# A change to a kernel

A Trainium2 kernel in Tile for eight cores. Each change is traced through the code before it is run; then its result is given, and at the end why.

## The inputs

From the reference program:

~~~python
D_MODEL = 2048
BATCH = 1
SEQ = 256
DEPTH = 1
CHUNK = 64
N_META = 16
LEFT_PAD = CHUNK - N_META
Q_BLOCK = 128
MLA_HEADS = 16
Q_LORA = 512
KV_LORA = 512
QK_NOPE = 128
QK_ROPE = 64
V_HEAD = 128
MLA_WIDTH = MLA_HEADS * V_HEAD
MLA_SCALE = (QK_NOPE + QK_ROPE) ** -0.5
RET_HEADS = 8
RET_DK = 256
RET_DV = 256
RET_WIDTH = RET_HEADS * RET_DV
ROPE_BASE = 10000.0
IN_SIZES = (Q_LORA, KV_LORA, QK_ROPE, RET_HEADS * RET_DK, RET_HEADS * RET_DK, RET_WIDTH, RET_WIDTH, D_MODEL, D_MODEL)
IN_WIDTH = sum(IN_SIZES)
N_GROUPS = 4
EXPERTS_PER_GROUP = 8
N_EXPERTS = N_GROUPS * EXPERTS_PER_GROUP
TOP_K = 2
D_FF_EXPERT = 512
MOE_BLOCK = 128
ALPHA = (2.0 * DEPTH) ** 0.25
BETA = (8.0 * DEPTH) ** -0.25
LN_EPS = 1e-5
kernel_name = 'hybrid_mla_retention_hmoe_deepnorm'
_drawn_inputs = setup_float32
def setup_float32(seed: int = 0) -> dict:
    key = jax.random.key(0)
    ks = jax.random.split(key, 24)
    f32 = jnp.float32
    def nrm(k, shape, scale):
        return jax.random.normal(k, shape, f32) * scale
    return {
        'x': nrm(ks[0], (BATCH, SEQ, D_MODEL), 1.0),
        'meta': nrm(ks[1], (N_META, D_MODEL), 1.0),
        'ln_in_g': 1.0 + nrm(ks[2], (D_MODEL,), 0.02),
        'ln_in_b': nrm(ks[3], (D_MODEL,), 0.02),
        'w_in': nrm(ks[4], (DEPTH, D_MODEL, IN_WIDTH), D_MODEL ** -0.5),
        'w_uq': nrm(ks[5], (DEPTH, Q_LORA, MLA_HEADS * (QK_NOPE + QK_ROPE)), Q_LORA ** -0.5),
        'w_ukv': nrm(ks[6], (DEPTH, KV_LORA, MLA_HEADS * (QK_NOPE + V_HEAD)), KV_LORA ** -0.5),
        'cq_g': 1.0 + nrm(ks[7], (DEPTH, Q_LORA), 0.02),
        'ckv_g': 1.0 + nrm(ks[8], (DEPTH, KV_LORA), 0.02),
        'ret_gn_g': 1.0 + nrm(ks[9], (DEPTH, RET_WIDTH), 0.02),
        'w_pa': nrm(ks[10], (DEPTH, MLA_WIDTH, D_MODEL), BETA * MLA_WIDTH ** -0.5),
        'w_pb': nrm(ks[11], (DEPTH, RET_WIDTH, D_MODEL), BETA * RET_WIDTH ** -0.5),
        'w_out': nrm(ks[12], (DEPTH, D_MODEL, D_MODEL), BETA * D_MODEL ** -0.5),
        'ln1_g': 1.0 + nrm(ks[13], (DEPTH, D_MODEL), 0.02),
        'ln1_b': nrm(ks[14], (DEPTH, D_MODEL), 0.02),
        'w_group': nrm(ks[15], (DEPTH, D_MODEL, N_GROUPS), D_MODEL ** -0.5),
        'b_group': nrm(ks[16], (DEPTH, N_GROUPS), 0.01),
        'w_expert': nrm(ks[17], (DEPTH, D_MODEL, N_EXPERTS), D_MODEL ** -0.5),
        'b_expert': nrm(ks[18], (DEPTH, N_EXPERTS), 0.01),
        'w1': nrm(ks[19], (DEPTH, N_EXPERTS, D_MODEL, D_FF_EXPERT), D_MODEL ** -0.5),
        'w3': nrm(ks[20], (DEPTH, N_EXPERTS, D_MODEL, D_FF_EXPERT), D_MODEL ** -0.5),
        'w2': nrm(ks[21], (DEPTH, N_EXPERTS, D_FF_EXPERT, D_MODEL), BETA * D_FF_EXPERT ** -0.5),
        'ln2_g': 1.0 + nrm(ks[22], (DEPTH, D_MODEL), 0.02),
        'ln2_b': nrm(ks[23], (DEPTH, D_MODEL), 0.02),
    }
def setup_float32(seed=0):
    import zlib
    import numpy as np
    out = dict(_drawn_inputs(seed))
    spreads = {}
    factors = {'w_uq': 2.671,
     'cq_g': 8.0,
     'ckv_g': 8.0,
     'ret_gn_g': 32.166,
     'b_expert': 16.603,
     'ln2_g': 22.495,
     'ln2_b': 22.981,
     'b_group': 40.806}
    for name, (base, spread) in spreads.items():
        noise = np.random.default_rng([zlib.crc32(name.encode()), seed]).standard_normal(out[name].shape)
        drawn = base * np.exp(spread * noise) if base else spread * noise
        out[name] = __import__('jax').numpy.asarray(drawn.astype(out[name].dtype))
    for name, factor in factors.items():
        out[name] = (out[name] * factor).astype(out[name].dtype)
    return out
def setup_inputs():
    return {k: jnp.asarray(v).astype(jnp.bfloat16) for k, v in setup_float32(0).items()}
~~~

## The kernel

This version passes the check below. Parts that the changes do not touch are left out, as marked.

~~~python
import numpy as np
import ml_dtypes
import concourse.bass as bass
import concourse.tile as tile
from concourse import mybir
from concourse.kernels.custom_comms.mesh import (
    tile_mesh_allgather_device,
    tile_mesh_alltoall_device,
)
F32 = mybir.dt.float32
BF16 = mybir.dt.bfloat16
H16 = mybir.dt.float16
U32 = mybir.dt.uint32
ALU = mybir.AluOpType
ACT = mybir.ActivationFunctionType
AX = mybir.AxisListType
NC = 8
GROUPS = [list(range(NC))]
D = 2048
KT = 16
NX = 256
NM = 16
NT = NX + NM
EPS = 1e-5
ALPHA = 2.0 ** 0.25
MLA_SCALE = 192.0 ** -0.5
CAP = 64
ROUND = CAP
ARENA = 36 * 1024 + 512 + 20 * 8192
DEPTH_Q = 4
PAYF = NT // 2 + 4
O_RQ = 1088
O_RK = O_RQ + 2048
O_RV = O_RK + 2048
O_RG = O_RV + 2048
O_GA = O_RG + 2048
O_GB = O_GA + 2048
def input_shard_spec():
    ax = ("core_a", "core_b", "hbm")
    return {
# ... lines 41 to 47 left out
        "w1": (None, ax, None, None),
        "w3": (None, ax, None, None),
        "w2": (None, ax, None, None),
    }
def _positions():
    pos = np.zeros(NT)
    pos[:NX] = NM + np.arange(NX)
    pos[NX:] = np.arange(NM)
    return pos
def _rope(dim):
    inv = 10000.0 ** (-np.arange(0, dim, 2, dtype=np.float64) / dim)
    ang = inv[:, None] * _positions()[None, :]
    return np.cos(ang), np.sin(ang)
def _consts():
# ... lines 62 to 67 left out
    e["blk"][:] = (q[:, None] == q[None, :]) / D
    e["ident"] = np.ascontiguousarray(np.eye(128).astype(np.float16)).view(np.float32)
    selk = np.zeros((24, 6, 128))
    for i in range(6):
        for p in range(128):
            selk[i * 4 + p % 4, i, p] = 1
    selk = selk.reshape(24, -1)
    cb, sb = _rope(256)
    rt = {"cosb": cb, "sinb": sb}
    ca, sa = _rope(64)
    rt["cosa"] = np.concatenate([ca] * 4, 0)
    rt["sina"] = np.concatenate([-sa, -sa, sa, sa], 0)
    ind = np.zeros((2, 128))
    ind[0, :64] = 1
# ... lines 82 to 85 left out
    for t in range(2):
        for j in range(2):
            mneg[j, t, :] = np.where(tok_chunk > 2 * t + j, -1e30, 0.0)
    bf["mneg"] = mneg.reshape(2, -1)
    pa = np.zeros((128, 128))
    pb = np.zeros((128, 128))
    for blk in range(4):
        for i in range(32):
            pa[(blk // 2) * 32 + i, blk * 32 + i] = 1
            pb[(1 - blk // 2) * 32 + i, blk * 32 + i] = 1
    hf["perma"], hf["permb"] = pa, pb
    hf["upper"] = np.triu(np.ones((128, 128)), 1) - 4096.0 * np.eye(128)
    band = np.zeros((128, 135))
    for p in range(128):
        band[p, 7 + 8 * (p % 16)] = 1
    hf["band"] = band
    f["iota"] = np.broadcast_to(np.where(np.arange(CAP) < ROUND, np.arange(CAP) - 4096.0, 1e6), (128, CAP))
    f["io32"] = np.broadcast_to(np.arange(32), (128, 32))
    f["grp32"] = np.broadcast_to(np.arange(32) // 8, (128, 32))
    hm = np.zeros((128, 2))
    for p in range(128):
        hm[p, (p // 32) % 2] = 1
    f["hmask"] = hm
    dec = np.zeros((8, 128, 2, NX))
    n = np.arange(NX)
    for h in range(8):
        g = 1.0 - 2.0 ** (-5.0 - h)
        d = n[None, :] - np.arange(128)[:, None]
        dec[h, :, 0, :] = np.where(d >= 0, g ** np.maximum(d, 0), 0.0) / 16.0
        dec[h, :NM, 1, :] = g ** (16 + n[None, :] - np.arange(NM)[:, None]) / 16.0
    return bf, hf, f, e, selk, dec.astype(np.float32), rt
def _pack(parts, dt):
    offs, cols, o = {}, [], 0
    for k, v in parts.items():
        offs[k] = (o, v.shape[1])
        cols.append(v)
        o += v.shape[1]
    return offs, np.ascontiguousarray(np.concatenate(cols, 1).astype(dt))
PLACED = {
    "selk": (0, 6.3, 1536), "lnr": (0, 6.3, 1024), "cfl": (0, 9, 520), "rt": (0, 5, 2176), "dec": (0, 3, 1024), "decm": (0, 3, 1024), "wr": (0, 8, 1280), "cb": (0, 5, 1344), "ch": (0, 17, 1038), "est": (0, 17, 768),
    "wre": (0, 3, 1024), "wrg": (0, 3, 128), "ones": (0, 9, 256),
    "lnv0": (0, 1, 1024), "lnv1": (0, 1, 1024), "lnv2": (6.3, 8, 1024), "lnv3": (6.3, 8, 1024), "lnv4": (6.3, 17, 1024), "lnv5": (6.3, 17, 1024),
    "xo": (0, 0, 1024), "xm": (0, 0, 1024), "l0h": (0, 0, 1024), "lmh": (0, 0, 1024), "l0hr": (0, 1, 1024), "lmhr": (0, 3, 512),
    "l0t1": (0, 1, 2048), "lmt1": (0, 0, 2048), "l1t1": (8, 9, 2048), "l2t1": (17, 17, 2048), "sqj": (0, 17, 1024),
    "hall": (0, 6, 8192), "payf": (1, 2, 560), "csq": (1, 1, 1088), "callf": (0, 4, 4480), "h0": (1, 8, 2048),
    "sd": (3, 3, 1536), "kvt": (4, 6, 3072), "qn": (4, 5, 1024), "qrh": (4, 5, 1024), "kn": (5, 5, 1088), "krw": (2, 2, 544), "kro": (2, 5, 544),
    "rot_rq": (2, 3, 1024), "rot_rk": (2, 3, 1088), "rvT": (2, 3, 1088), "rv": (2, 3, 1536), "gT": (3, 4, 2048), "wrp": (3, 4, 2048), "oT": (3, 6, 2048),
    "qr": (4, 5, 512), "prb0": (5, 6, 1088), "prb1": (5, 6, 1088), "gate_ga": (5, 6.6, 1024), "gate_gb": (6, 6.3, 1024), "m_pb": (6.3, 7, 2048), "m_pa": (6.6, 7, 2048),
    "pT0": (6, 6, 1536), "pT1": (6, 6, 1536), "mT": (6.6, 7, 1024), "oall1": (3, 6.3, 8192), "oall0": (4, 6.6, 8192),
    "part": (7, 8, 8192), "recv": (6, 8, 8192), "l1r": (8, 8, 2048), "h1b": (8, 9, 1024), "h1all": (7, 16, 8192), "hr": (8, 8, 1024), "h1": (8, 17, 2048),
    "P": (9, 9, 1024), "PW": (9, 9, 1024), "xT": (9, 14, 8192), "PWT": (9, 16, 1024), "Y": (12, 16, 8192), "part2": (9, 17, 8192), "recv2": (14, 17, 8192),
    "P2": (14.5, 14.5, 1024), "PW2": (14.5, 14.5, 1024), "PWT2": (14.5, 14.5, 1024), "xT2": (14.5, 14.5, 8192), "Y2": (14.5, 14.5, 8192),
    "x1_0": (14.5, 14.5, 8192), "x1_1": (14.5, 14.5, 8192), "x3_0": (14.5, 14.5, 8192), "x3_1": (14.5, 14.5, 8192),
    "x2_0_0": (14.5, 14.5, 8192), "x2_0_1": (14.5, 14.5, 8192), "x2_1_0": (14.5, 14.5, 8192), "x2_1_1": (14.5, 14.5, 8192),
    "l2r": (17, 17, 2048), "yo": (17, 17, 1024), "yall0": (16, 17, 4096), "yall1": (16, 17, 4096),
    "w_c": (0, 2.1, 8192), "w_rq": (0, 2, 8192), "w_rk": (0, 2.1, 8192), "w_rv": (0, 2.2, 8192), "w_rg": (0, 3, 8192), "w_lat": (0, 4, 8192), "w_ga": (0, 5, 8192), "w_gb": (0, 6, 8192),
    "w_pb": (0, 6.3, 8192), "w_pa": (0, 6.6, 8192), "w_o": (0, 7, 8192),
}
FIRST_EXPERT_STAGE = 2.2
STAGES = [0, 1, 2, 2.1, 2.2, 3, 4, 5, 6, 6.3, 6.6, 7, 8, 9, 10, 11, 12, 13, 14, 14.5, 15, 16, 17]
class Plan:
    def __init__(self, size):
        self.size, self.placed, self.base = size, {}, 0
    def find(self, n, p0, p1):
        busy = sorted((o, o + m) for o, m, q0, q1 in self.placed.values() if q0 <= p1 and p0 <= q1 and o + m > self.base)
        at = self.base
        for lo, hi in busy:
            if lo - at >= n:
                break
            at = max(at, hi)
        return at if at + n <= self.size else None
    def add(self, name, n, p0, p1):
        n = -(-n // 32) * 32
        at = self.find(n, p0, p1)
        assert at is not None, f"no room for {name}"
        self.placed[name] = (at, n, p0, p1)
    def close_small(self):
        self.base = max(o + m for o, m, _, _ in self.placed.values())
    def add_early(self, name, n, p0, p1):
        for p in [q for q in STAGES if p0 <= q <= p1]:
            if self.find(n, p, p1) is not None:
                self.add(name, n, p, p1)
                return p
        raise AssertionError(f"no room for {name}")
def kernel(tc, ins, outs):
    nc = tc.nc
    out = outs[0]
    cbf, chf, cf, ce, cselk, cdec, crt = _consts()
    obf, abf = _pack(cbf, ml_dtypes.bfloat16)
    ohf, ahf = _pack(chf, np.float16)
    of, af = _pack(cf, np.float32)
    ort, art = _pack(crt, np.float16)
    oe, ae = _pack(ce, np.float32)
    d_e = nc.inline_tensor(ae, "cst_e")
    d_sk = nc.inline_tensor(np.ascontiguousarray(cselk.astype(ml_dtypes.bfloat16)), "cst_sk")
    d_oh = nc.inline_tensor(np.ascontiguousarray(np.eye(8).astype(ml_dtypes.bfloat16)), "cst_oh")
# ... lines 182 to 187 left out
    with (
        tc.sbuf_pool(name="const", bufs=1) as cp,
        tc.sbuf_pool(name="act", bufs=1) as ap,
        tc.sbuf_pool(name="tmp", bufs=2) as tp,
        tc.sbuf_pool(name="tq", bufs=5) as tq,
        tc.sbuf_pool(name="arena", bufs=1) as ar,
        tc.psum_pool(name="ps", bufs=8) as pp,
    ):
        _n = [0]
        def psum(dt=F32):
            _n[0] += 1
            return pp.tile([128, 2048 // (4 if dt == F32 else 2)], dt, name=f"ps{_n[0]}", tag="ps")
        plan = Plan(ARENA)
        for nm, (p0, p1, n) in sorted(PLACED.items(), key=lambda kv: (kv[1][2] >= 8192, kv[1][0] - kv[1][1], -kv[1][2])):
            if n >= 8192 and not plan.base:
                plan.close_small()
            plan.add(nm, n, p0, p1)
        order = []
        for pr_ in range(2):
            for e in (2 * pr_, 2 * pr_ + 1):
                order += [(f"w{x}_{e}_{half}", 10 + e + pr_) for half in range(2) for x in (1, 3)]
            order += [(f"w2_{2 * pr_ + ee}_{half}", 12 + 3 * pr_) for half in range(2) for ee in range(2)]
        loads, stage = {}, FIRST_EXPERT_STAGE
        for nm, last in order:
            stage = plan.add_early(nm, 8192, stage, last)
            loads.setdefault(stage, []).append(nm)
        def A(shape, dt, name):
            if name not in plan.placed:
                return ap.tile(shape, dt, name=name)
            return ar.tile(shape, dt, name=name, offset=plan.placed[name][0])
        wexp = {}
        def start_stage(p):
            for nm in loads.get(p, ()):
                x, e, half = nm[1], int(nm[3]), int(nm[5])
                t = A([128, 4096], BF16, nm)
                if x == "2":
                    v = t[:].rearrange("p (f c) -> p f c", f=4)
                    wexp[nm] = v
                    if e % 2:
                        for c2 in range(2):
                            for ee in (e - 1, e):
                                src = ins["w2"][0, ee, :, half * 1024:(half + 1) * 1024].rearrange("(f p) c -> p f c", p=128)
                                for f in range(2):
                                    sl = (slice(None), slice(2 * f, 2 * f + 2), slice(c2 * 512, (c2 + 1) * 512))
                                    wdma(wexp[f"w2_{ee}_{half}"][sl], src[sl])
                else:
                    v = t[:].rearrange("p (k c) -> p k c", k=KT)
                    wload(v, ins["w" + x][0, e, :, half * 256:(half + 1) * 256].rearrange("(k p) c -> p k c", p=128))
                wexp[nm] = v
        _e = [0]
        def evac(out_ap, in_ap):
            _e[0] += 1
            if _e[0] % 2:
                nc.vector.tensor_copy(out_ap, in_ap)
            else:
                nc.scalar.copy(out_ap, in_ap)
        issued = []
        gate = []
        small = []
        def wdma(out_ap, in_ap):
            i = nc.sync.dma_start(out=out_ap, in_=in_ap)
            if len(issued) >= DEPTH_Q:
                tc.add_manual_dep(
                    i.ins, issued[-DEPTH_Q].ins.name,
                    mybir.DependencyInfo(mybir.DependencyClass.Sync, mybir.DependencyReason.DATA))
            while gate:
                tc.add_manual_dep(
                    i.ins, gate.pop().ins.name,
                    mybir.DependencyInfo(mybir.DependencyClass.Sync, mybir.DependencyReason.DATA))
            issued.append(i)
            if small:
                o, src = small.pop(0)
                nc.sync.dma_start(out=o, in_=src)
        def wload(t3, src):
            n = t3.shape[1]
            if n >= 4:
                for q in range(4):
                    sl = slice(q * n // 4, (q + 1) * n // 4)
                    wdma(t3[:, sl], src[:, sl])
            else:
                m = t3.shape[2] // 2
                for j in range(n):
                    for q in range(2):
                        sl = slice(q * m, (q + 1) * m)
                        wdma(t3[:, j, sl], src[:, j, sl])
        est = A([128, ae.shape[1]], F32, "est")
        blkm = est[:, oe["blk"][0]:oe["blk"][0] + 128]
        ident = est[:, oe["ident"][0]:oe["ident"][0] + 64].bitcast(H16)
        selk = A([24, 6, 128], BF16, "selk")
        lnr = A([24, 512], BF16, "lnr")
        lnames = ("ln_in_g", "ln_in_b", "ln1_g", "ln1_b", "ln2_g", "ln2_b")
        def lnload(eng, i):
            nm = lnames[i]
            v = ins[nm][:] if nm.startswith("ln_in") else ins[nm][0, :]
            eng.dma_start(out=lnr[i * 4:(i + 1) * 4], in_=v.rearrange("(c n) -> c n", c=4))
        xo = A([128, 512], BF16, "xo")
        nc.sync.dma_start(out=xo[:], in_=ins["x"][0].rearrange("i (c n) -> (i c) n", c=4))
        nc.scalar.dma_start(out=selk[:].rearrange("p i m -> p (i m)"), in_=d_sk[:, :])
        lnload(nc.scalar, 0)
        lnload(nc.scalar, 1)
        nc.sync.dma_start(out=est[:], in_=d_e[:, :])
        w_in = ins["w_in"]
        def win_cols(off, n):
            return w_in[0, :, bass.ds(off, n)].rearrange("(k p) c -> p k c", p=128)
        wc = A([128, 4096], BF16, "w_c")
        wc3 = wc[:].rearrange("p (k c) -> p k c", k=KT)
        pid = nc.sync.partition_id()
        wdma(wc3[:, :, 128:192], w_in[0, :, 1024:1088].rearrange("(k p) c -> p k c", p=128))
        wdma(wc3[:, :, 0:128], win_cols(pid * 128, 128))
        xm = A([64, 512], BF16, "xm")
        nc.scalar.dma_start(out=xm[:], in_=ins["meta"][:, :].rearrange("i (c n) -> (i c) n", c=4))
        vec8 = A([8, 128], BF16, "vec8")
        nc.sync.dma_start(out=vec8[0:4], in_=ins["cq_g"][0, :].rearrange("(k p) -> k p", p=128))
        nc.sync.dma_start(out=vec8[4:8], in_=ins["ckv_g"][0, :].rearrange("(k p) -> k p", p=128))
        oh = A([8, 1], BF16, "oh")
        nc.sync.dma_start(out=oh[:], in_=d_oh[bass.ds(pid, 1), :].rearrange("o p -> p o"))
        wmain = {}
        def load_main(nm, src):
            t = A([128, 4096], BF16, "w_" + nm)
            t3 = t[:].rearrange("p (k c) -> p k c", k=KT)
            wload(t3, src)
            wmain[nm] = t3
        def CB(k):
            if k == "ident":
                return ident
            if k in ohf:
                o, n = ohf[k]
                return ch[:, o:o + n]
            o, n = obf[k]
            return cb[:, o:o + n]
        def CF(k):
            if k in ort:
                o, n = ort[k]
                return rt[:, o:o + n]
            o, n = of[k]
            return cfl[:, o:o + n]
        nhalf = A([128, 1], F32, "nh")
        nc.vector.memset(nhalf[:], -0.5)
        onef = A([128, 1], F32, "onef")
        nc.vector.memset(onef[:], 1.0)
# ... lines 328 to 331 left out
        def rsqrt(ap_, n=1):
            nc.gpsimd.tensor_tensor(ap_, ap_, nhalf[0:ap_.shape[0], 0:1].broadcast_to([ap_.shape[0], n]), op=ALU.pow)
        epsr = A([1, 4], F32, "epsr")
        nc.vector.memset(epsr[:], 0.0)
# ... lines 336 to 340 left out
        def spread(i):
            p = psum()
            rows = 8 if i < 2 else 24
            nc.tensor.matmul(p[:], selk[0:rows, i, :], lnr[0:rows], start=True, stop=True)
            tl = A([128, 512], BF16, f"lnv{i}")
            nc.scalar.copy(tl[:], p[:])
            lnv.append(tl)
        def ln_tail(src, s2, n, nm, g, ei):
# ... lines 349 to 354 left out
            rs = A([128, 1], F32, nm + "rs")
            var = nc.vector.scalar_tensor_tensor(rs[0:n], mn[0:n, 0:1], mn[0:n, 2:3], mn[0:n, 1:2], op0=ALU.mult, op1=ALU.add)
            rsqrt(rs[0:n])
            t1 = A([128, 512], F32, nm + "t1")
            cen = nc.vector.scalar_tensor_tensor(t1[0:n], src, mn[0:n, 0:1], g, op0=ALU.subtract, op1=ALU.mult)
            tc.add_manual_dep(
                cen.ins, var.ins.name, mybir.DependencyInfo(mybir.DependencyClass.NoSync, mybir.DependencyReason.DATA))
            return t1, rs
        spread(0)
        spread(1)
        sqj = A([128, 512], H16, "sqj")
        def ln_in(src, n, nm, after=None):
            s2 = A([128, 2], F32, nm + "s2")
            red = nc.vector.tensor_reduce(s2[0:n, 0:1], src, axis=AX.X, op=ALU.add)
            if after is not None:
                tc.add_manual_dep(
                    red.ins, after.ins.name, mybir.DependencyInfo(mybir.DependencyClass.NoSync, mybir.DependencyReason.DATA))
            nc.scalar.activation(sqj[0:n], src, ACT.Square, accum_out=s2[0:n, 1:2])
            t1, rs = ln_tail(src, s2[0:n], n, nm, lnv[0][0:n], 0)
            h16 = A([128, 512], H16, nm + "h")
            hw = nc.vector.scalar_tensor_tensor(h16[0:n], t1[0:n], rs[0:n, 0:1], lnv[1][0:n], op0=ALU.mult, op1=ALU.add)
            hr = A([128, 4 * n], H16, nm + "hr")
            hr4 = hr[:].rearrange("p (j c i) -> p j i c", j=4, c=4)
            for b in range(2):
                pt = psum(H16)
                for j in range(2):
                    nc.tensor.transpose(pt[:, j * n:(j + 1) * n], h16[0:n, (2 * b + j) * 128:(2 * b + j + 1) * 128], ident[0:n, 0:n])
                pt4 = pt[:, 0:2 * n].rearrange("p (j i c) -> p j i c", j=2, c=4)
                ev = (nc.scalar.copy if b else nc.vector.tensor_copy)(hr4[:, 2 * b:2 * b + 2], pt4)
            return t1, rs, hr, ev, hw
        t1_0, rs_0, hr0, ev0, hw0 = ln_in(xo[:], 128, "l0")
        hallt = A([128, NC, 512], H16, "hall")
        tile_mesh_allgather_device(tc, hallt[:], hr0[:], "R p f -> S p R f", replica_groups=GROUPS)
        ch = A([128, ahf.shape[1]], H16, "ch")
        cfl = A([128, af.shape[1]], F32, "cfl")
        cb = A([2, abf.shape[1]], BF16, "cb")
        rt = A([128, art.shape[1]], H16, "rt")
        dec = A([128, NX], F32, "dec")
        decm = A([NM, NX], F32, "decm")
        gnr = A([2, 128], BF16, "gnr")
        wr = A([128, 4, 4, 40], BF16, "wr")
        nc.vector.memset(wr[:], 0.0)
        wrg = A([128, 4, 4, 4], BF16, "wrg")
        wre = A([128, 4, 4, 32], BF16, "wre")
        rb = A([1, 40], BF16, "rb")
        nc.vector.memset(rb[:], -1e30)
        nc.sync.dma_start(out=rt[:], in_=d_rt[:, :])
        nc.sync.dma_start(out=ch[:], in_=d_hf[:, :])
        small += [
            (cb[:], d_bf[:, :]),
            (dec[:], d_dec[bass.ds(pid, 1), :, :].rearrange("o p n -> p (o n)")),
            (decm[:], d_dm[bass.ds(pid, 1), :, :].rearrange("o p n -> p (o n)")),
            (gnr[:], ins["ret_gn_g"][0, :].rearrange("(j p) -> j p", j=2)),
            (cfl[:], d_f[:, :]),
            (wrg[:], ins["w_group"][0].rearrange("(c p j) e -> p c j e", c=4, j=4)),
            (wre[:], ins["w_expert"][0].rearrange("(c p j) e -> p c j e", c=4, j=4)),
            (rb[:, 0:4], ins["b_group"][0:1, :]),
            (rb[:, 8:40], ins["b_expert"][0:1, :]),
        ]
        small += [(lnr[i * 4:(i + 1) * 4], ins[lnames[i]][0, :].rearrange("(c n) -> c n", c=4)) for i in range(2, 6)]
        gate.append(ev0)
        load_main("rq", win_cols(pid * 256 + O_RQ, 256))
# ... lines 417 to 421 left out
        wukv = wlat[:, 1536:3584].rearrange("p (s c) -> p s c", s=4)
        wdma(wuq, ins["w_uq"][0].rearrange("(s p) c -> p s c", p=128))
        wdma(wukv, ins["w_ukv"][0].rearrange("(s p) c -> p s c", p=128))
        nc.gpsimd.tensor_copy(wr[:, :, :, 0:4], wrg[:])
        nc.gpsimd.tensor_copy(wr[:, :, :, 8:40], wre[:])
        load_main("ga", win_cols(pid * 256 + O_GA, 256))
        load_main("gb", win_cols(pid * 256 + O_GB, 256))
        for nm in ("pb", "pa"):
            load_main(nm, ins["w_" + nm][0].rearrange("(k p) c -> p k c", p=128))
        wo = A([128, 4096], BF16, "w_o")
        wo3 = wo[:].rearrange("p (j c) -> p j c", j=2)
        wload(wo3, ins["w_out"][0].rearrange("(j p) c -> p j c", p=128))
        _, _, hm, _, _ = ln_in(xm[:], 64, "lm", hw0)
        hv = hallt[:].rearrange("p r (j c i) -> p r j c i", j=4, c=4)
        hmv = hm[:].rearrange("p (j c i) -> p j c i", j=4, c=4)
        def hx(k):
            c, j = divmod(k, 4)
            return hv[:, :, j, c, :]
        def o3(p_ap):
            return p_ap.rearrange("p (r i) -> p r i", r=8)
        def projT(w3, c0, m, meta):
            px = psum()
            for k in range(KT):
                nc.tensor.matmul(o3(px[0:m, 0:NX]), w3[:, k, c0:c0 + m], hx(k), start=k == 0, stop=k == KT - 1)
            if not meta:
                return px, None
            pm = psum()
            for k in range(KT):
                nc.tensor.matmul(pm[0:m, 0:NM], w3[:, k, c0:c0 + m], hmv[:, k % 4, k // 4, :], start=k == 0, stop=k == KT - 1)
            return px, pm
        start_stage(1)
# ... lines 453 to 474 left out
        h0 = A([128, 512], F32, "h0")
        nc.vector.scalar_tensor_tensor(h0[:], t1_0[:], rs_0[:, 0:1], lnv[1][:], op0=ALU.mult, op1=ALU.add)
        start_stage(2)
        def rope_key():
            px, pm = projT(wc3, 128, 64, True)
            krw = A([64, NT], H16, "krw")
            nc.scalar.copy(krw[:, 0:NX], px[0:64, 0:NX])
            nc.scalar.copy(krw[:, NX:NT], pm[0:64, 0:NM])
            krA, krB = psum(), psum()
            nc.tensor.matmul(krA[:, 0:NT], CB("perma")[0:64], krw[:], start=True, stop=True)
            nc.tensor.matmul(krB[:, 0:NT], CB("permb")[0:64], krw[:], start=True, stop=True)
            kro = A([128, NT], H16, "kro")
            rope_mix(kro[:], krA[:, 0:NT], krB[:, 0:NT], CF("cosa"), CF("sina"), NT)
            return kro
        def rope_mix(dst, A, B, cos, sin, n):
            t1 = tq.tile([128, NT], F32, name="rt1", tag="t")
            t2 = tq.tile([128, NT], F32, name="rt2", tag="t")
            nc.vector.tensor_tensor(t1[:, :n], A, cos, op=ALU.mult)
            nc.vector.tensor_tensor(t2[:, :n], B, sin, op=ALU.mult)
            nc.vector.tensor_tensor(dst, t1[:, :n], t2[:, :n], op=ALU.add)
        rot = {}
        for nm, n in (("rq", NX), ("rk", NT)):
            r = A([128, 2, n], H16, "rot_" + nm)
            ph = [projT(wmain[nm], half * 128, 128, n == NT) for half in range(2)]
            for i, lo, w in ((0, 0, NX), (1, NX, NM)):
# ... lines 500 to 503 left out
                tt = [tq.tile([128, NT], F32, name=f"q{j}", tag="t") for j in range(4)]
# ... lines 505 to 514 left out
        for half in range(2):
# ... lines 516 to 537 left out
        for half in range(2):
            px, _ = projT(wmain["rg"], half * 128, 128, False)
            th = tq.tile([128, NX], F32, name="gth", tag="t")
# ... lines 541 to 552 left out
        for t in range(2):
# ... lines 554 to 557 left out
            st = tp.tile([128, 6], F32, name="gst", tag="gst")
            mv = tp.tile([128, 2], F32, name="gmv", tag="gmv")
            nc.vector.bn_stats(st[:], po[:, 0:256])
            nc.vector.bn_aggr(mv[:], st[:])
            rs = tp.tile([128, 1], F32, name="grs", tag="grs")
            nc.vector.tensor_scalar(rs[:], mv[:, 1:2], EPS, None, op0=ALU.add)
            rsqrt(rs[:])
            ob = tp.tile([128, 256], H16, name="ob", tag="ob")
# ... lines 566 to 615 left out
        for h in range(2):
            for t in range(2):
# ... lines 618 to 622 left out
                mx = tp.tile([128, 1], F32, name="mx", tag="mx")
                nc.vector.tensor_reduce(mx[:], pS[:, 0:NT], axis=AX.X, op=ALU.max, negate=True)
                nb = tp.tile([128, 1], F32, name="nb", tag="nb")
                nc.vector.tensor_tensor(nb[:], mx[:], r5[:, t:t + 1], op=ALU.mult)
                pr = tq.tile([128, NT], F32, name="pr", tag="t")
                sm = tp.tile([128, 1], F32, name="sm", tag="sm")
                nc.scalar.activation(pr[:], pS[:, 0:NT], ACT.Exp, bias=nb[:, 0:1], scale=r5[:, t:t + 1], accum_out=sm[:])
                ri = tp.tile([128, 1], F32, name="ri", tag="ri")
# ... lines 631 to 637 left out
        def merge_gate(nm):
            g = A([128, 2, NX], H16, "gate_" + nm)
            for j in range(2):
                pg, _ = projT(wmain[nm], j * 128, 128, False)
                nc.scalar.activation(g[:, j, :], pg[:, 0:NX], ACT.Tanh, scale=0.5)
            gt[nm] = g
        def merge_proj(b, nm, gn):
            m = A([128, 2, NX], F32, "m_" + nm)
            o4 = oall[b][:].rearrange("p r (j n) -> p (r j) n", j=2)
            for j in range(2):
                pm = psum()
                for k in range(KT):
                    nc.tensor.matmul(pm[:, 0:NX], wmain[nm][:, k, j * 128:(j + 1) * 128], o4[:, k, :], start=k == 0, stop=k == KT - 1)
                nc.vector.scalar_tensor_tensor(m[:, j, :], gt[gn][:, j, :], 1.0, pm[:, 0:NX], op0=ALU.add, op1=ALU.mult)
            return m
# ... lines 653 to 655 left out
        for h in range(2):
# ... lines 657 to 664 left out
            nc.scalar.copy(pT[h][:, 1, 128:NX], pPT[:, 256:384])
            nc.scalar.copy(pT[h][:NM, 2, :], pPT[:NM, 384:640])
        for h in range(2):
            po = psum()
# ... lines 669 to 682 left out
        for j in range(2):
            nc.vector.tensor_tensor(mT[:, j, :], ma[:, j, :], mb[:, j, :], op=ALU.add)
        start_stage(7)
        part = A([128, 4096], H16, "part")
# ... lines 687 to 695 left out
        def fold(src, order):
            p = psum()
            for i, u in enumerate(order):
                nc.tensor.matmul(p[:], CB("band")[:, 7 - u:135 - u], src[:, i * 512:(i + 1) * 512], start=i == 0, stop=i == 7)
            return p
        def ln_res(pf, sc, res, nm, g, b, dst):
            r = A([128, 512], F32, nm + "r")
            s2 = A([128, 2], F32, nm + "s2")
            nc.vector.scalar_tensor_tensor(r[:], pf[:], sc, res, op0=ALU.mult, op1=ALU.add, accum_out=s2[:, 0:1])
            nc.scalar.activation(sqj[:], r[:], ACT.Square, accum_out=s2[:, 1:2])
            t1, rs = ln_tail(r[:], s2[:], 128, nm, g, 2)
            if dst is not None:
                nc.vector.scalar_tensor_tensor(dst, t1[:], rs[:, 0:1], b, op0=ALU.mult, op1=ALU.add)
            return t1, rs
        pf = fold(recv, range(8))
# ... lines 711 to 717 left out
        for b in range(2):
            pt = psum(H16)
            for j in range(2):
                nc.tensor.transpose(pt[:, j * 128:(j + 1) * 128], h1j[:, 2 * b + j, :], ident)
            pt4 = pt[:, 0:256].rearrange("p (j i c) -> p j i c", j=2, c=4)
            (nc.scalar.copy if b else nc.vector.tensor_copy)(hr4[:, 2 * b:2 * b + 2], pt4)
        T = 32
        pl, plb = psum(), psum()
        n = 0
        for j in range(4):
            for c in range(4):
                lhs = hr[:, j, c * 32:(c + 1) * 32]
                nc.tensor.matmul(plb[0:T, 0:40], lhs, wr[:, c, j, :], start=n == 0, stop=False)
                nc.tensor.matmul(pl[0:T, 0:40], lhs, wr[:, c, j, :], start=n == 0, stop=n == 15)
                n += 1
        nc.tensor.matmul(plb[0:T, 0:40], oneb[:], rb[:], start=False, stop=True)
# ... lines 734 to 740 left out
        nc.vector.tensor_scalar(eb[:], CF("grp32")[:T], gf[:, 0:1], -1e30, op0=ALU.not_equal, op1=ALU.mult)
        nc.vector.tensor_tensor(eb[:], eb[:], plb[0:T, 8:40], op=ALU.add)
        e8 = A([T, 8], F32, "e8")
        ei = A([T, 8], U32, "ei")
# ... lines 745 to 755 left out
        tw = A([T, 1], F32, "tw")
        nc.scalar.activation(tw[:], dl[:], ACT.Tanh, scale=0.5)
        gm = A([T, 1], F32, "gm")
        nc.vector.tensor_reduce(gm[:], pl[0:T, 0:4], axis=AX.X, op=ALU.max, negate=True)
# ... lines 760 to 767 left out
        S2 = A([T, 32], F32, "S2")
        nc.vector.scalar_tensor_tensor(S2[:], M0[:], 2.0, dM[:], op0=ALU.mult, op1=ALU.add)
        nc.vector.tensor_scalar(S2[:], S2[:], gp[:, 0:1], None, op0=ALU.mult)
        nc.vector.tensor_scalar(tw[:], tw[:], gp[:, 0:1], None, op0=ALU.mult)
        G = A([T, 32], F32, "G")
        nc.vector.scalar_tensor_tensor(G[:], dM[:], tw[:, 0:1], S2[:], op0=ALU.mult, op1=ALU.add)
        Gm = A([128, 2, 4], F32, "Gm")
        tile_mesh_alltoall_device(tc, Gm[:], G[:], "R (a t) (S e) -> S (R a) t e", sizes={"t": 2, "a": 16, "e": 4}, replica_groups=GROUPS, stream="gates")
# ... lines 776 to 783 left out
        def onehot(P, PW, src):
            nc.vector.tensor_tensor(
                P[:], CF("iota").unsqueeze(1).broadcast_to([128, 8, CAP]), src.unsqueeze(2).broadcast_to([128, 8, CAP]), op=ALU.is_equal)
            nc.vector.scalar_tensor_tensor(
                PW[:], P[:], 0.5, gflat.unsqueeze(2).broadcast_to([128, 8, CAP]), op0=ALU.mult, op1=ALU.mult)
        def gather(xT, P):
            Pt = P[:].rearrange("p (t e) s -> p t (e s)", t=2)
            for k in range(KT):
                px = psum()
                for t in range(2):
                    nc.tensor.matmul(px[:, 0:4 * CAP], h1all[:, t * D + k * 128:t * D + (k + 1) * 128], Pt[:, t, :], start=t == 0, stop=t == 1)
                evac(xT[:, k, :], px[:, 0:4 * CAP])
        def weights_T(PWT, PW):
            PWt = PW[:].rearrange("p (t e) s -> p t (e s)", t=2)
            pw = psum(H16)
            for pr_ in range(2):
                for t in range(2):
                    nc.tensor.transpose(pw[:, (pr_ * 2 + t) * 128:(pr_ * 2 + t + 1) * 128], PWt[:, t, pr_ * 128:(pr_ + 1) * 128], ident)
            nc.scalar.copy(PWT[:].rearrange("p a b n -> p (a b n)"), pw[:, 0:512])
        P = A([128, 8, CAP], H16, "P")
        PW = A([128, 8, CAP], H16, "PW")
        xT = A([128, KT, 4 * CAP], H16, "xT")
        PWT = A([128, 2, 2, 128], H16, "PWT")
        onehot(P, PW, pP[:, 0:8])
        gather(xT, P)
        weights_T(PWT, PW)
        h1 = A([128, 512], F32, "h1")
        nc.vector.scalar_tensor_tensor(h1[:], t1[:], rs[:, 0:1], lnv[3][:], op0=ALU.mult, op1=ALU.add)
        nc.vector.tensor_copy(pos[:], pP[:, 0:8])
        pn = psum()
# ... lines 814 to 819 left out
        Y = A([128, 2, D], H16, "Y")
        part2 = A([128, 4, 2, 512], H16, "part2")
        nc.gpsimd.memset(part2[:], 0.0)
        recv2 = A([128, 4096], H16, "recv2")
        def up(e, hh, w, xT):
            for half in range(2):
                pa_, pb_ = psum(), psum()
                for x, p in ((1, pa_), (3, pb_)):
                    tv = w(x, half)
                    for f in range(2):
                        for k in range(KT):
                            nc.tensor.matmul(p[:, f * CAP:(f + 1) * CAP], tv[:, k, f * 128:(f + 1) * 128], xT[:, k, e * CAP:(e + 1) * CAP], start=k == 0, stop=k == KT - 1)
                th = tq.tile([128, 2 * CAP], F32, name="eth", tag="t")
                nc.scalar.activation(th[:], pa_[:, 0:2 * CAP], ACT.Tanh, scale=0.5)
                nc.vector.scalar_tensor_tensor(th[:], th[:], 1.0, pa_[:, 0:2 * CAP], op0=ALU.add, op1=ALU.mult)
                nc.vector.tensor_tensor(hh[:, half * 2:half * 2 + 2, :].rearrange("p f s -> p (f s)"), th[:], pb_[:, 0:2 * CAP], op=ALU.mult)
        def down(pr_, hs, c, w2, Y):
            py = psum()
            for f in range(4):
                for ee in range(2):
                    nc.tensor.matmul(py[ee * 64:(ee + 1) * 64, :], hs[ee][:, f, :], w2(ee, c // 2)[:, f, (c % 2) * 512:(c % 2 + 1) * 512], start=f == 0, stop=f == 3)
            evac(Y[:, pr_, c * 512:(c + 1) * 512], py[:])
        def combine(c, PWT, Y):
            ps = []
            for t in range(2):
                p = psum()
                nc.tensor.matmul(p[:], ident, part2[:, c, t, :], start=True, stop=False)
                nc.tensor.matmul(p[:], PWT[:, 0, t, :], Y[:, 0, c * 512:(c + 1) * 512], start=False, stop=False)
                ps.append(p)
            yield
            for t in range(2):
                nc.tensor.matmul(ps[t][:], PWT[:, 1, t, :], Y[:, 1, c * 512:(c + 1) * 512], start=False, stop=True)
                evac(part2[:, c, t, :], ps[t][:])
            yield
        def send(c):
            tile_mesh_alltoall_device(
                tc, recv2[:, c * 1024:(c + 1) * 1024], part2[:, c].rearrange("p t n -> p (t n)"),
                "R (S a) f -> S (R a) f", replica_groups=GROUPS, stream=f"part{c}")
        def overflow_rounds():
            over = nc.values_load(mosti[0:1, 0:1], min_val=0, max_val=NX)
            with tc.If(over > ROUND):
                with tc.For_i(0, 3, 1):
                    nc.vector.tensor_scalar(pos[:], pos[:], -float(ROUND), None, op0=ALU.add)
                    P2 = A([128, 8, CAP], H16, "P2")
                    PW2 = A([128, 8, CAP], H16, "PW2")
                    xT2 = A([128, KT, 4 * CAP], H16, "xT2")
                    PWT2 = A([128, 2, 2, 128], H16, "PWT2")
                    Y2 = A([128, 2, D], H16, "Y2")
                    onehot(P2, PW2, pos[:])
                    gather(xT2, P2)
                    weights_T(PWT2, PW2)
                    for pr_ in range(2):
                        hs, w2s = [], {}
                        for ee in range(2):
                            e = 2 * pr_ + ee
                            w13 = {}
                            for half in range(2):
                                for x in (1, 3):
                                    t = A([128, 4096], BF16, f"x{x}_{half}")
                                    v = t[:].rearrange("p (k c) -> p k c", k=KT)
                                    nc.gpsimd.dma_start(out=v, in_=ins[f"w{x}"][0, e, :, half * 256:(half + 1) * 256].rearrange("(k p) c -> p k c", p=128))
                                    w13[x, half] = v
                                t = A([128, 4096], BF16, f"x2_{ee}_{half}")
                                v = t[:].rearrange("p (f c) -> p f c", f=4)
                                nc.gpsimd.dma_start(out=v, in_=ins["w2"][0, e, :, half * 1024:(half + 1) * 1024].rearrange("(f p) c -> p f c", p=128))
                                w2s[ee, half] = v
                            hh = tp.tile([128, 4, CAP], H16, name="hh2", tag=f"hx{ee}")
                            up(e, hh, lambda x, half: w13[x, half], xT2)
                            hs.append(hh)
                        for c in range(4):
                            down(pr_, hs, c, lambda ee, half: w2s[ee, half], Y2)
                    for c in range(4):
                        for _ in combine(c, PWT2, Y2):
                            pass
        for pr_ in range(2):
            hs = []
            for ee in range(2):
                e = pr_ * 2 + ee
                start_stage(10 + e + pr_)
                hh = tp.tile([128, 4, CAP], H16, name="hh", tag=f"hh{ee}")
                up(e, hh, lambda x, half: wexp[f"w{x}_{e}_{half}"], xT)
                hs.append(hh)
            if pr_:
                start_stage(14.5)
                overflow_rounds()
            start_stage(12 + 3 * pr_)
            for c in range(4):
                cmb = combine(c, PWT, Y)
                if pr_:
                    next(cmb)
                down(pr_, hs, c, lambda ee, half: wexp[f"w2_{2 * pr_ + ee}_{half}"], Y)
                if pr_:
                    next(cmb)
                    send(c)
        pf2 = fold(recv2, [t * 4 + c for c in range(4) for t in range(2)])
        yo = A([128, 512], BF16, "yo")
        o2 = out[0].rearrange("(q t) (c h n) -> q (t c) h n", t=2, c=4, h=2)
        t1, rs = ln_res(pf2, 1.0 / ALPHA, h1[:], "l2", lnv[4][:], lnv[5][:], None)
        for h in range(2):
            cs = slice(h * 256, (h + 1) * 256)
            nc.vector.scalar_tensor_tensor(yo[:, cs], t1[:, cs], rs[:, 0:1], lnv[5][:, cs], op0=ALU.mult, op1=ALU.add)
            yall = A([128, 2048], BF16, f"yall{h}")
            tile_mesh_allgather_device(tc, yall[:], yo[:, cs], "R (a u) n -> S (R a) (u n)", sizes={"u": 8, "a": 16}, replica_groups=GROUPS, stream=f"half{h}")
            (nc.scalar if h else nc.sync).dma_start(out=o2[:, :, h, :], in_=yall[:].rearrange("p (u n) -> p u n", u=8))
~~~

## The check

Each version is built for the chip and then run in the instruction-level simulator with its race detector on. The run must end, and the outputs must be finite and agree with the reference within bounds. A version can fail by a data race, a semaphore race, a deadlock, NaN or inf, wrong values, a read of memory that it has not written, or a refusal by the build. The simulator fills memory that was never written with NaN and refuses most reads of bytes that still belong to an earlier tile. Tile gives a tile its slot at its first write; tiles of one tag take their slots in the order in which the code first writes them, while other ready work may be reordered; a deadlock over slots is found when the kernel is built.

## Change 1, to the kernel above

~~~diff
--- before.py
+++ after.py
@@ -135,7 +135,7 @@
     "part": (7, 8, 8192), "recv": (6, 8, 8192), "l1r": (8, 8, 2048), "h1b": (8, 9, 1024), "h1all": (7, 16, 8192), "hr": (8, 8, 1024), "h1": (8, 17, 2048),
     "P": (9, 9, 1024), "PW": (9, 9, 1024), "xT": (9, 14, 8192), "PWT": (9, 16, 1024), "Y": (12, 16, 8192), "part2": (9, 17, 8192), "recv2": (14, 17, 8192),
     "P2": (14.5, 14.5, 1024), "PW2": (14.5, 14.5, 1024), "PWT2": (14.5, 14.5, 1024), "xT2": (14.5, 14.5, 8192), "Y2": (14.5, 14.5, 8192),
-    "x1_0": (14.5, 14.5, 8192), "x1_1": (14.5, 14.5, 8192), "x3_0": (14.5, 14.5, 8192), "x3_1": (14.5, 14.5, 8192),
+    "hrow": (14.5, 14.5, 1024), "hx0": (14.5, 14.5, 512), "hx1": (14.5, 14.5, 512), "x13_0": (14.5, 14.5, 16384), "x13_1": (14.5, 14.5, 16384),
     "x2_0_0": (14.5, 14.5, 8192), "x2_0_1": (14.5, 14.5, 8192), "x2_1_0": (14.5, 14.5, 8192), "x2_1_1": (14.5, 14.5, 8192),
     "l2r": (17, 17, 2048), "yo": (17, 17, 1024), "yall0": (16, 17, 4096), "yall1": (16, 17, 4096),
     "w_c": (0, 2.1, 8192), "w_rq": (0, 2, 8192), "w_rk": (0, 2.1, 8192), "w_rv": (0, 2.2, 8192), "w_rg": (0, 3, 8192), "w_lat": (0, 4, 8192), "w_ga": (0, 5, 8192), "w_gb": (0, 6, 8192),
@@ -282,10 +282,10 @@
             eng.dma_start(out=lnr[i * 4:(i + 1) * 4], in_=v.rearrange("(c n) -> c n", c=4))
         xo = A([128, 512], BF16, "xo")
         nc.sync.dma_start(out=xo[:], in_=ins["x"][0].rearrange("i (c n) -> (i c) n", c=4))
+        lnload(nc.scalar, 0)
+        nc.sync.dma_start(out=est[:], in_=d_e[:, :])
         nc.scalar.dma_start(out=selk[:].rearrange("p i m -> p (i m)"), in_=d_sk[:, :])
-        lnload(nc.scalar, 0)
-        lnload(nc.scalar, 1)
-        nc.sync.dma_start(out=est[:], in_=d_e[:, :])
+        lnload(nc.sync, 1)
         w_in = ins["w_in"]
         def win_cols(off, n):
             return w_in[0, :, bass.ds(off, n)].rearrange("(k p) c -> p k c", p=128)
@@ -872,19 +872,26 @@
                         hs, w2s = [], {}
                         for ee in range(2):
                             e = 2 * pr_ + ee
-                            w13 = {}
+                            hr_ = A([CAP, 512], H16, "hrow")
                             for half in range(2):
-                                for x in (1, 3):
-                                    t = A([128, 4096], BF16, f"x{x}_{half}")
-                                    v = t[:].rearrange("p (k c) -> p k c", k=KT)
-                                    nc.gpsimd.dma_start(out=v, in_=ins[f"w{x}"][0, e, :, half * 256:(half + 1) * 256].rearrange("(k p) c -> p k c", p=128))
-                                    w13[x, half] = v
+                                v = A([128, KT, 512], BF16, f"x13_{half}")
+                                for x in (0, 1):
+                                    nc.gpsimd.dma_start(out=v[:, :, x * 256:(x + 1) * 256], in_=ins[("w1", "w3")[x]][0, e, :, half * 256:(half + 1) * 256].rearrange("(k p) c -> p k c", p=128))
                                 t = A([128, 4096], BF16, f"x2_{ee}_{half}")
-                                v = t[:].rearrange("p (f c) -> p f c", f=4)
-                                nc.gpsimd.dma_start(out=v, in_=ins["w2"][0, e, :, half * 1024:(half + 1) * 1024].rearrange("(f p) c -> p f c", p=128))
-                                w2s[ee, half] = v
-                            hh = tp.tile([128, 4, CAP], H16, name="hh2", tag=f"hx{ee}")
-                            up(e, hh, lambda x, half: w13[x, half], xT2)
+                                w2s[ee, half] = t[:].rearrange("p (f c) -> p f c", f=4)
+                                nc.gpsimd.dma_start(out=w2s[ee, half], in_=ins["w2"][0, e, :, half * 1024:(half + 1) * 1024].rearrange("(f p) c -> p f c", p=128))
+                                p = psum()
+                                for k in range(KT):
+                                    nc.tensor.matmul(p[0:CAP, :], xT2[:, k, e * CAP:(e + 1) * CAP], v[:, k, :], start=k == 0, stop=k == KT - 1)
+                                th = tq.tile([128, 256], F32, name="oth", tag="t")
+                                nc.scalar.activation(th[0:CAP], p[0:CAP, 0:256], ACT.Tanh, scale=0.5)
+                                nc.vector.scalar_tensor_tensor(th[0:CAP], th[0:CAP], 1.0, p[0:CAP, 0:256], op0=ALU.add, op1=ALU.mult)
+                                nc.vector.tensor_tensor(hr_[:, half * 256:(half + 1) * 256], th[0:CAP], p[0:CAP, 256:512], op=ALU.mult)
+                            hh = A([128, 4, CAP], H16, f"hx{ee}")
+                            pt = psum(H16)
+                            for f in range(4):
+                                nc.tensor.transpose(pt[:, f * CAP:(f + 1) * CAP], hr_[:, f * 128:(f + 1) * 128], ident[0:CAP, 0:CAP])
+                            nc.scalar.copy(hh[:].rearrange("p f s -> p (f s)"), pt[:, 0:4 * CAP])
                             hs.append(hh)
                         for c in range(4):
                             down(pr_, hs, c, lambda ee, half: w2s[ee, half], Y2)
~~~

### Trace

1. The hunks in order.
 - `PLACED`: the entries `x1_*` and `x3_*` (4 × 8192) go. `hrow` (1024), `hx0` and `hx1` (512 each), and `x13_0` and `x13_1` (16384 each) come, all at stage 14.5.
 - Initial DMAs: `lnload(0)` moves ahead of `selk` on scalar, `est` moves up on sync, and `lnload(1)` moves from scalar to sync.
 - `overflow_rounds`: `up` is replaced by token-major matmuls into one bank per half, with gate and up columns side by side, a `hrow` tile, four transposes and a copy into `hx{ee}`. The `tp` tags `hx0` and `hx1` go, and `tq` tag `t` gets a tile `oth`.

2. Does the arena still place everything? Large tiles come after small ones, sorted by lifetime and then size. In 8192-byte slots from `plan.base`, `h1all` (7,16) takes slot 0, `part2` (9,17) slot 1, `xT` (9,14) slot 2, `Y` (12,16) slot 3 and `recv2` (14,17) slot 4. At 14.5 `xT` is gone, so slots 2 and 5 upwards are free. The zero-length entries sort by `-n`. `x13_0` cannot use the single slot 2 and takes 5–6; `x13_1` takes 7–8. The six of 8192 (`xT2`, `Y2`, four `x2_*`) take slot 2 and 9–13. The old ten entries filled the same slots: 2 and 5–13. The union at 14.5 is unchanged, so `add_early` sees the same gaps and gives every expert weight the same stage and address.

3. Does the small region grow `plan.base`? At 14.5 the small entries are `lnv4`, `lnv5`, `est`, `ch`, `sqj`, `h1`, `PWT`, `P2`, `PW2`, `PWT2` and the new 2048 bytes, roughly 13 KiB. Stage 3 alone holds `sd`, `rot_rq`, `rot_rk`, `rvT`, `rv`, `gT`, `wrp` and `oT` (about 13 KiB) on top of `rt`, `cfl`, `callf` and others. The new entries have zero length and overlap no other stage's short tiles, so they move nothing placed earlier. The base is set elsewhere. Meanwhile `tp` loses two tags of two 512-byte slots. Space is not a fault.

4. Initial DMAs: who writes `lnr[0:8]` before `spread(0)` reads it? `lnload(nc.scalar, 0)` writes rows 0–3 and `lnload(nc.sync, 1)` rows 4–7. The matmul `selk[0:rows, i, :], lnr[0:rows]` with `rows` = 8 reads both, plus `selk`. Completion across queues is unordered, as the Trainium skill states for DMAs, so the matmul must wait for all three. The writes are issued through tiles, and each tile's writers are recorded by tile access, so the read carries waits on each queue. The two writes cover disjoint partitions. Rows 8–23 still come from `small` before `spread` for i ≥ 2. `est` has the same single writer, and `d_e` is a constant. None of these calls passes through `wdma`, so `issued` and `gate` keep their contents.

5. Weight tile shape: `A([128, KT, 512], BF16, ...)` is 16 × 512 × 2 = 16384 bytes, equal to its entry. x = 0 writes columns 0:256 from `w1`, x = 1 columns 256:512 from `w3`; each source view is [128, 16, 256], matching the destination. The SBUF partition is dim 0. Every column read by `v[:, k, :]` is written. Both are SWDGE without a cast, bf16 to bf16, with 512-byte source runs as before.

6. The matmul: stationary `xT2[:, k, e*64:(e+1)*64]` is [128, 64], moving `v[:, k, :]` is [128, 512], output `p[0:64, :]` is 512 fp32, which is exactly one bank, the limit in the Trainium skill's PSUM page. For e = 0 columns 0:64 are taken; e = 3 takes 192:256, inside `4 * CAP` = 256. k = 0 has start and k = 15 stop; only one group uses this bank, so no second start clears its bits. Is fp16 stationary with bf16 moving new? `down` has this pairing: `hs[ee][:, f, :]` fp16 against bf16 `w2`. Both are 2-byte operands, and no fp32 operand is mixed in.

7. Activation: `th` is [128, 256] F32, 1024 bytes, under the tag's 272 × 4 = 1088. Tanh reads `p[0:64, 0:256]`; DVE then forms (tanh + 1) · a, and the product with `p[0:64, 256:512]`. Each DVE instruction has one PSUM input and one SBUF input, so the second-PSUM-input rule is met, and all start at partition 0. The bank is read by ACT and then by DVE; DVE needs `th` from Tanh, so those accesses are ordered. The value is 2·silu(a)·b, the same factor as in `up`, cancelled by the 0.5 in `PW`. Partitions 64–127 of `th` are neither written nor read.

8. Layout: `hr_[s, half*256 + c]` holds feature half·256 + c. The old `hh[p, half*2 + f, s]` held feature half·256 + f·128 + p. Transpose f = 0 takes columns 0:128 into `pt[:, 0:64]`; f = 2 takes 256:384 into `pt[:, 128:192]`, the first block of half 1; f = 3 ends at column 256. `pt` has 1024 fp16 columns. After the copy, `hh[p, f, s]` is feature f·128 + p of slot s, which is what `down` pairs with `w2` rows `(f p)`. The transposes are fp16 in, fp16 out, identity `ident[0:64, 0:64]`, runs of 64 elements starting on 4-byte boundaries, so the paired two-byte writes land in place. They overwrite without accumulating.

9. Could reuse of the offsets deadlock or race? `hrow` for e = 1 is written by DVE after the e = 0 transposes release it. `x13_0` for e = 1 waits for e = 0's matmuls, whose inputs sit earlier in the GpSimd queue. For pr_ = 1, `x2_0_0` waits for pr_ = 0's `down` calls; these need `hx0`, `hx1` and DMAs all issued earlier. `hx0` of pr_ = 1 is copied by ACT after those same `down` reads. All edges point backwards in program order. PSUM needs `p` per half and `pt`, each closed before long, with 8 buffers; `combine` in the main loop starts after `overflow_rounds`.

10. Names: `w13` has no remaining reader, and `up` is still called by the main path with `wexp`. `hr_` differs from the router's `hr`, and `p`, `t`, `v` are local to `overflow_rounds`. `w2s[ee, half]` is assigned before its use as `out=`. Whether the overflow branch runs depends on the routing counts; both outcomes are covered, since the branch was checked as if taken.

11. The riskiest new access is `hx{ee}` read by `down` after a changed orientation; it closes on `pt[:, f * CAP:(f + 1) * CAP], hr_[:, f * 128:(f + 1) * 128]`, which restores the earlier layout. Arena placement closes on the identical slot union at 14.5. The unprinted parts (`_consts`, `ln_tail`) do not bear on the new lines beyond the identity, whose printed definition is an fp16 eye. No fault was found; the forecast is a pass.

Verdict before the run: it passes the check (chance of passing: 90 in 100).

### Result

The version deadlocked.

~~~text
concourse.bass_interp.DeadlockException: Deadlock detected!
Tile hx0_2205 (needed by I-2211, InstTensorCopy from kernel.py::894) is waiting for a slot of tag 'offset=6944 bytes=512 bufs=1 align_bytes=32' of pool 'arena' (bufs=1); live tiles on the bytes of that tag's free slots: cfl_190.
Tile x2_0_0_2316 (needed by I-2317, InstDMACopy from kernel.py::882) is waiting for a slot of tag 'offset=116160 bytes=8192 bufs=1 align_bytes=32' of pool 'arena' (bufs=1); all of that tag's slots are held by x2_0_0_2156.
Tile x2_0_1_2342 (needed by I-2343, InstDMACopy from kernel.py::882) is waiting for a slot of tag 'offset=124352 bytes=8192 bufs=1 align_bytes=32' of pool 'arena' (bufs=1); all of that tag's slots are held by x2_0_1_2182.
Tile x13_0_2373 (needed by I-2374, InstDMACopy from kernel.py::879) is waiting for a slot of tag 'offset=75200 bytes=16384 bufs=1 align_bytes=32' of pool 'arena' (bufs=1); all of that tag's slots are held by x13_0_2313.
Tile x2_1_0_2376 (needed by I-2377, InstDMACopy from kernel.py::882) is waiting for a slot of tag 'offset=132544 bytes=8192 bufs=1 align_bytes=32' of pool 'arena' (bufs=1); all of that tag's slots are held by x2_1_0_2216.
Tile x13_1_2399 (needed by I-2400, InstDMACopy from kernel.py::879) is waiting for a slot of tag 'offset=91584 bytes=16384 bufs=1 align_bytes=32' of pool 'arena' (bufs=1); all of that tag's slots are held by x13_1_2339.
Tile x2_1_1_2402 (needed by I-2403, InstDMACopy from kernel.py::882) is waiting for a slot of tag 'offset=140736 bytes=8192 bufs=1 align_bytes=32' of pool 'arena' (bufs=1); all of that tag's slots are held by x2_1_1_2242.
If the tiles on a line above must be live at the same time, raise bufs= for their tag or give some of them another tag.
If tiles on the same bytes must be live at the same time, give one of them other bytes, for example with offset= or a larger ring window.
[cut]
~~~

## Trying a fix

The first line names `hx0_2205`, 512 bytes at 6944, blocked by `cfl_190`. `PLACED` ends `cfl` at 9, but `onehot(P2, PW2, pos[:])` reads `CF("iota")` from it in `overflow_rounds`, on each iteration of `For_i`. It therefore stays live through the loop in which `hx0` needs its bytes. `ch`, `sqj`, `est`, `lnv4`, `lnv5` and `h1` fill 0 to 6944, `cfl` 6944 to 7488 and `ones` ends at 7744, where `PWT` begins. At 14.5 the plan sees an 800-byte gap at 6944: too small for the 1024-byte tiles, but the change's new 512-byte entry `hx0` fits. The `x2_*` and `x13_*` lines follow, since `down` lacks `hx0`; the message is cut after its advice. A repair must declare the lifetime to 14.5. Moving `hx0` alone would leave the false one. `lnv3` is also read past its 8, but before the loop, and `P` and `PW` miss its bytes.

~~~diff
--- before.py
+++ after.py
@@ -123,5 +123,5 @@
     return offs, np.ascontiguousarray(np.concatenate(cols, 1).astype(dt))
 PLACED = {
-    "selk": (0, 6.3, 1536), "lnr": (0, 6.3, 1024), "cfl": (0, 9, 520), "rt": (0, 5, 2176), "dec": (0, 3, 1024), "decm": (0, 3, 1024), "wr": (0, 8, 1280), "cb": (0, 5, 1344), "ch": (0, 17, 1038), "est": (0, 17, 768),
+    "selk": (0, 6.3, 1536), "lnr": (0, 6.3, 1024), "cfl": (0, 14.5, 520), "rt": (0, 5, 2176), "dec": (0, 3, 1024), "decm": (0, 3, 1024), "wr": (0, 8, 1280), "cb": (0, 5, 1344), "ch": (0, 17, 1038), "est": (0, 17, 768),
     "wre": (0, 3, 1024), "wrg": (0, 3, 128), "ones": (0, 9, 256),
     "lnv0": (0, 1, 1024), "lnv1": (0, 1, 1024), "lnv2": (6.3, 8, 1024), "lnv3": (6.3, 8, 1024), "lnv4": (6.3, 17, 1024), "lnv5": (6.3, 17, 1024),
~~~

The longer lifetime sorts `cfl` to 2848, and `lnv4`, `lnv5` and `h1` move up by 544 to end at 7488. `ones` stays at 7488 to 7744, so at 14.5 only 256 bytes remain before `PWT`; `hx0` goes to 12864 and `hx1` to 13376. Tiles in the early gap shift by 544, and `plan.base` stays 34240. The risk is a second late reader or a value fault hidden by the deadlock; neither shows in the printed lines. Chance of passing: 88 in 100.

The patched version passed the check.

The run confirms that the longer lifetime of `cfl` ends the deadlock, and the check found no second fault on the paths that it ran; the patched version was not run on a chip. The patch cures the fault and keeps the whole change. It gives up `cfl`'s 544 bytes for reuse between stages 9 and 14.5. "A repair must declare the lifetime to 14.5" is too strong: `hx0` at other bytes would also do, with the wrong entry left standing. "`P` and `PW` miss its bytes" is right: worked out from `PLACED`, `lnv3` has bytes 13120 to 14144 and `PW` has 9792 to 10816, with and without the patch. The late read of `lnv3` is harmless here. The late read of `lnv3`, in the write of `h1`, is outside the loop and needs nothing from `PW`.

## Why change 1 failed

The rule that decides the case is that a tile waits for the last use of an older tile on its bytes, and a read in a loop body keeps a tile that was written before the loop live until the loop is over. A tile first written inside that loop can therefore not take those bytes. The planner goes by the declared lifetimes alone and does not see the read. The first half of the rule shows in the message; the second is inferred from the message and agrees with the run. Before the change size was the protection: the smallest arena tile of the loop, 1024 bytes, did not fit in the 800-byte gap.

On a chip. The build stops while the instructions are being ordered, so no program exists and nothing reaches a chip.

The trace in hindsight. Step 9 went wrong: "All edges point backwards in program order." It compared `hx0` only with its own earlier tile and never asked which older tile had owned those bytes, nor whether that tile was read in the same loop.

Step 3 prepared the miss. It listed the small tiles of stage 14.5 from the declared stages, so `cfl` was left out, and concluded that the new entries "move nothing placed earlier". That is true, but the danger was the reverse: landing on something declared dead and still read.

Step 11 repeated the miss: "Arena placement closes on the identical slot union at 14.5" speaks only of the 8192-byte slots, while `hx0` lies in the small region below them. Step 10 checked names and not lifetimes. Following `onehot` to `CF("iota")` and on to `cfl[:, o:o + n]`, then setting that against `(0, 9, 520)`, would have shown it.

Step 3's stage 3 sum is 12416 bytes, nearer 12 KiB than 13. Step 2's slots agree with the printed offsets.

To carry over. When a change adds a tile to an arena planned from declared lifetimes, check the declared last stage of older tiles against their real last read, through helper functions and inside loops, since a new small tile can fall on bytes whose owner is still live.
